# A change to a kernel

A Trainium2 kernel in Tile. Each change is traced through the code before it is run; then its result is given, and at the end why.

## The inputs

From the reference program:

~~~python
D_MODEL = 1024
BATCH = 1
SEQ = 2048
DEPTH = 1
DEC_BATCH = 8
DEC_SEQ = 16
PAST_LEN = 2048
CHUNK = 64
POOL_WIDTH = D_MODEL // 1
POOL_GROUPS = 4
POOL_GROUP_DIM = POOL_WIDTH // POOL_GROUPS
POOL_WINDOWS = (2, 4, 8, 16)
POOL_HIST = max(POOL_WINDOWS) - 1
SSD_WIDTH = D_MODEL
SSD_HEAD_DIM = 64
SSD_HEADS = SSD_WIDTH // SSD_HEAD_DIM
SSD_GROUPS = 2
SSD_HEADS_PER_GROUP = SSD_HEADS // SSD_GROUPS
SSD_STATE = 128
SSD_CONV = 4
SSD_CHUNK = CHUNK
CONV_DIM = SSD_WIDTH + 2 * SSD_GROUPS * SSD_STATE
MIX_WIDTH = POOL_WIDTH + SSD_WIDTH
D_IN_PROJ = POOL_WIDTH + SSD_WIDTH + CONV_DIM + SSD_HEADS
D_FF = 4 * D_MODEL
EPS = 1e-6
kernel_name = "hymba_pool_ssd_streaming_step"
~~~

The reference program's inputs, by name, type and shape:

~~~text
x_prompt: float32 [1, 2048, 1024]
x_sample: float32 [8, 16, 1024]
cache_pool: float32 [1, 8, 15, 1024]
cache_conv: float32 [1, 8, 3, 1536]
state_ssm: float32 [1, 8, 16, 64, 128]
c_prompt: float32 [1, 1024]
c_sample: float32 [8, 1024]
norm_mix_w: float32 [1, 1024]
norm_ffn_w: float32 [1, 1024]
w_ada: float32 [1, 1024, 6144]
b_ada: float32 [1, 6144]
w_in: float32 [1, 1024, 3600]
pool_w: float32 [1, 4, 256, 256]
pool_b: float32 [1, 4, 256]
pool_scale: float32 [1, 1024]
conv_w: float32 [1, 4, 1536]
conv_b: float32 [1, 1536]
dt_bias: float32 [1, 16]
a_log: float32 [1, 16]
d_skip: float32 [1, 16]
ssd_norm_w: float32 [1, 1024]
w_out: float32 [1, 2048, 1024]
w_ff1: float32 [1, 1024, 4096]
b_ff1: float32 [1, 4096]
w_ff2: float32 [1, 4096, 1024]
b_ff2: float32 [1, 1024]
final_norm_w: float32 [1024]
~~~

## The kernel

This version passes the check below. Parts that the changes do not touch are left out, as marked.

~~~python
from contextlib import ExitStack
import numpy as np
import concourse.bass as bass
import concourse.tile as tile
from concourse import mybir
from concourse._compat import with_exitstack
F32 = mybir.dt.float32
F32R = mybir.dt.float32r
I32 = mybir.dt.int32
AF = mybir.ActivationFunctionType
ALU = mybir.AluOpType
PSUM = bass.MemoryType.PSUM
DRAM = bass.MemoryType.DRAM
P = 128
D = 1024
KT = 8
SEQ = 2048
NB = 8
DS = 16
NTOK = SEQ + NB * DS
EPS = 1e-6
TBS = [384, 384, 384, 384, 384, 256]
OFFS = [sum(TBS[:i]) for i in range(len(TBS))]
LAST = len(TBS) - 1
LP = TBS[LAST] - NB * DS
SUPERS = [[0, 1], [2, 3], [4, 5]]
TM = max(TBS)
FBS = [364, 364, 364, 364, 360, 360]
# ... lines 29 to 34 stand in the diff
                  ("snw", 8), ("bf1", 32), ("bf2", 8), ("bada", 48), ("dsk", 8), ("dtb", 1), ("alog", 16)]:
    _V[_name] = (_n, _n + _w)
    _n += _w
NV = _n
_C = {}
NCP = 192
_n = 0
for _name, _w in [("ident", 128), ("pcor", 64), ("mcaus", 128), ("mblk", 128), ("mstr", 128), ("bcol", 8),
                  ("sel", 32), ("ada", 18), ("mrg", 2)]:
    _C[_name] = (_n, _n + _w)
    _n += _w
NCST = _n
def _consts():
    c = np.zeros((P, NCST), np.float32)
    i = np.arange(P)
    def put(name, v):
        lo, hi = _C[name]
        c[:, lo:hi] = v
    put("ident", np.eye(P))
    le = (i[:, None] <= i[None, :])
    put("mcaus", le)
    put("mblk", le & (i[:, None] // DS == i[None, :] // DS))
    put("mstr", i[:, None] // DS == i[None, :] // DS)
    put("bcol", i[:, None] // DS == np.arange(NB)[None, :])
    t = np.arange(16)
    put("pcor", np.concatenate([w / np.minimum(w, t + 1.0) for w in (2, 4, 8, 16)])[None, :])
    def halves(cols):
        return np.concatenate([(i[:, None] % 32 == cols[None, :]) & (i[:, None] // 64 == q) for q in range(2)], axis=1)
    put("sel", halves(np.arange(16)))
    put("ada", halves(np.arange(9)))
    put("mrg", halves(np.array([16])))
    return c
WPRIO = 220
SPRIO = -60
CPRIO = 300
CPRIO2 = 100
EAR = 4
QB = 1
SCRATCH = 1024
ABANK = "g"
XPRIO = 200
XPRIO1 = 60
GB = 4
XB = 6
HPRIO = 200
NBUF = 3
MG = 4
OFILL = 3
WRB = 4
# ... lines 84 to 89 stand in the diff
YB = 2
U0 = 4
NL = 2
REUSE = "tile"
@with_exitstack
def hymba_step(ctx: ExitStack, tc: tile.TileContext, a, o):
    nc = tc.nc
    V, S, T_, DQ = nc.vector, nc.scalar, nc.tensor, nc.sync
    cp = ctx.enter_context(tc.tile_pool(name="cp", bufs=1))
    wp = ctx.enter_context(tc.tile_pool(name="wp", bufs=3))
    dr = ctx.enter_context(tc.tile_pool(name="dr", bufs=1, space=DRAM))
    csp = cp.tile([P, NCP], F32, name="csp")
    vec = cp.tile([P, NV], F32, name="vec")
    sm = ctx.enter_context(tc.tile_pool(name="sm", bufs=2))
    phase = ExitStack()
    ps = ctx.enter_context(tc.tile_pool(name="psa", bufs=1, space=PSUM))
    hp = ctx.enter_context(tc.tile_pool(name="hp", bufs=1))
    ca = phase.enter_context(tc.tile_pool(name="ca", bufs=1))
    tp = phase.enter_context(tc.tile_pool(name="tpa", bufs=2))
    csa = ca.tile([P, NCST - NCP], F32, name="csa")
    cT = tp.tile([P, KT, 9], F32, tag="m", name="cT", bufs=3)
    with tc.high_priority(offset=CPRIO):
        DQ.dma_start(cT, a["cT"])
        DQ.dma_start(vec, a["vecs"])
    with tc.high_priority(offset=CPRIO2):
        DQ.dma_start(csp, a["cst"][:, 0:NCP])
        DQ.dma_start(csa, a["cst"][:, NCP:])
    def bank(pool, tag, bufs):
        return pool.tile([P, 512], F32, tag=tag, name=tag, bufs=bufs)
    def stage():
        return hp.tile([P, 15 + TM], F32, tag="x", name="x", bufs=XB)
    def htile(dt=F32R):
        return hp.tile([P, TM], dt, tag="h", name="h", bufs=32)
    def C(name, rows=P):
        lo, hi = _C[name]
        if hi <= NCP:
            return csp[0:rows, lo:hi]
        return csa[0:rows, lo - NCP:hi - NCP]
    def VC(name, i=0):
        lo, _ = _V[name]
        return vec[:, lo + i:lo + i + 1]
    def VS(name):
        lo, hi = _V[name]
        return vec[:, lo:hi]
# ... lines 134 to 137 left out
    A1 = cp.tile([P, KT, 9], F32, name="A1")
    g1b = cp.tile([P, KT, 9], F32, name="g1b")
    pbias = cp.tile([P, KT], F32, name="pbias")
    def wsplit(src, raw=None):
        with tc.high_priority(offset=WPRIO):
            raw = raw() if raw else wp.tile([P, 1024], F32, tag="wr", name="wr", bufs=WRB)
            DQ.dma_start(raw, src)
            wh = wp.tile([P, 1024], F32R, tag="wh", name="wh")
            S.copy(wh, raw)
            wl = wp.tile([P, 1024], F32R, tag="wl", name="wl")
            V.tensor_tensor(wl, raw, wh.bitcast(F32), op=ALU.subtract)
        return wh, wl
    def mm3(out, wh, wl, ah, al, start, stop, more=False):
        T_.matmul(out, lhsT=wh, rhs=ah, start=start, stop=False, skip_group_check=more)
        T_.matmul(out, lhsT=wh, rhs=al, start=False, stop=False, skip_group_check=more)
        T_.matmul(out, lhsT=wl, rhs=ah, start=False, stop=stop, skip_group_check=more)
# ... lines 154 to 158 left out
    S.activation(th0, cT, AF.Tanh, scale=0.5)
    V.scalar_tensor_tensor(th0, th0, 1.0, cT, op0=ALU.add, op1=ALU.mult)
    V.tensor_scalar(th0, th0, 0.5, None, op0=ALU.mult)
# ... lines 162 to 164 left out
    V.tensor_tensor(cs[:, :, 48], VS("pb"), cs[:, :, 16].bitcast(F32), op=ALU.subtract)
# ... lines 166 to 173 left out
    def ada_steps(js, raw=lambda i: None):
        pa = []
        def step(i, kk):
# ... lines 177 to 179 left out
            wh, wl = wsplit(a["wada"][js[i], :, kk * 1024:(kk + 1) * 1024], raw(kk))
# ... lines 181 to 184 left out
        def finish():
            p2 = rows_to_cols(pa[0], C("ada"))
            for i, j in enumerate(js):
                lo = _V["bada"][0] + 4 * j
# ... lines 189 to 191 left out
    def MOD(i, k):
        return mod[:, 8 * i + k, :]
    def rsqrt_diag(tp, acc, T, scale, epsval):
        n = -(-T // P)
        if T < n * P:
            V.memset(acc[:, T:n * P], 1.0)
        pn = bank(ps, "t", TB)
        for c in range(n):
            T_.matmul(pn[:, c:c + 1], lhsT=acc[:, c * P:(c + 1) * P], rhs=ones[:, 0:1], start=True, stop=True)
        v = sm.tile([P, 3], F32, tag="rv", name="v")
        V.tensor_scalar(v[:, :n], pn[:, :n], scale, epsval, op0=ALU.mult, op1=ALU.add)
        r = sm.tile([P, 3], F32, tag="rr", name="r")
        V.tensor_scalar(r[:, :n].bitcast(I32), v[:, :n].bitcast(I32), -0.5, float(0x5F3759DF), op0=ALU.mult, op1=ALU.add)
        t = sm.tile([P, 3], F32, tag="rt", name="t")
        r, t = r[:, :n], t[:, :n]
        V.tensor_tensor(t, r, r, op=ALU.mult)
        V.scalar_tensor_tensor(t, t, -0.5, v[:, :n], op0=ALU.mult, op1=ALU.mult)
        V.scalar_tensor_tensor(r, t, 1.5, r, op0=ALU.add, op1=ALU.mult)
        V.tensor_tensor(t, r, r, op=ALU.mult)
        V.tensor_tensor(t, t, v[:, :n], op=ALU.mult)
        w = sm.tile([P, 3], F32, tag="rw", name="w")[:, :n]
        V.tensor_scalar(w, t, 0.375, -1.25, op0=ALU.mult, op1=ALU.add)
        V.tensor_tensor(t, t, w, op=ALU.mult)
        V.scalar_tensor_tensor(r, t, 1.875, r, op0=ALU.add, op1=ALU.mult)
        dg = tp.tile([P, TM], F32, tag="n", name="dg", bufs=NBUF)
        V.tensor_tensor(dg[:, :n * P].rearrange("p (c i) -> p c i", c=n), ident.unsqueeze(1).broadcast_to([P, n, P]),
                        r.unsqueeze(2).broadcast_to([P, n, P]), op=ALU.mult)
        return dg
    def rsqrt_rows(tp, dg, T, tag="r", direct=False):
        pr = bank(ps, "t", TB)
        T_.matmul(pr[:, :T], lhsT=ones, rhs=dg[:, :T], start=True, stop=True)
        if direct:
            return pr
        rb = tp.tile([P, TM], F32, tag=tag, name="rb", bufs=2)
        S.copy(rb[:, :T], pr[:, :T])
        return rb
    def rsqrt_of(tp, acc, T, scale, epsval, tag="r", direct=False):
        return rsqrt_rows(tp, rsqrt_diag(tp, acc, T, scale, epsval), T, tag, direct)
    def sq_add(tp, acc, x, T, first):
        if first:
            S.activation(acc[:, :T], x, AF.Square)
        else:
            sq = tp.tile([P, TM], F32, tag="n", name="sq", bufs=NBUF)
            S.activation(sq[:, :T], x, AF.Square)
            V.tensor_tensor(acc[:, :T], acc[:, :T], sq[:, :T], op=ALU.add)
    def strm(col):
        return col[:, 1:9].unsqueeze(2).broadcast_to([P, NB, DS])
    def s3(ap):
        return ap.rearrange("p (b i) -> p b i", b=NB)
    def fdims(s):
        T = FBS[s]
        return T, FOFFS[s], s == FLAST, (FLP if s == FLAST else T)
    def dims(s):
        T = TBS[s]
        return T, OFFS[s], s == LAST, (LP if s == LAST else T)
    def affine(t, xk, r, dim, Ac, Bc):
        T, _, last, Tp = dim
        V.tensor_tensor(t, xk, r[:, :T], op=ALU.mult)
        S.activation(t[:, :Tp], t[:, :Tp], AF.Identity, scale=Ac[:, 0:1], bias=Bc[:, 0:1])
        if last:
            V.tensor_tensor(s3(t[:, Tp:T]), s3(t[:, Tp:T]), strm(Ac), op=ALU.mult)
            V.tensor_tensor(s3(t[:, Tp:T]), s3(t[:, Tp:T]), strm(Bc), op=ALU.add)
# ... lines 254 to 257 left out
        V.tensor_tensor(hL, t, hH.bitcast(F32), op=ALU.subtract)
# ... lines 259 to 265 left out
    def pool_tile(s, k, stage, swt, out):
        T, _, last, Tp = dims(s)
# ... lines 268 to 278 left out
        for src, nb, n, c0 in parts:
# ... lines 280 to 291 left out
    fill = []
    def filler(n):
        for _ in range(min(n, len(fill))):
            fill.pop(0)()
    def drain():
        while fill:
            filler(1)
    def merge_pool():
        pbk = bank(ps, "y", YB)
        for gg in range(2):
# ... lines 302 to 304 left out
            for g2 in range(2):
                g = 2 * gg + g2
                wh, wl = [], []
                for dt in range(2):
                    d = 2 * g + dt
                    raw = wp.tile([P, 1024], F32, tag="wr", name="wr", bufs=WRB)
                    DQ.dma_start(raw, a["wot"][d])
                    h = wp.tile([P, 1024], F32R, tag="wh", name="wh")
                    l = wp.tile([P, 1024], F32R, tag="wl", name="wl")
# ... lines 314 to 335 left out
    def phase_a(xp):
# ... lines 337 to 361 left out
        def load_x(s, k):
            T, t0, last, Tp = dims(s)
            x = stage()
            DQ.dma_start(x[:, :T], a["xT"][:, k, t0:t0 + T])
            return x[:, :T]
        def first_x(s, tag):
            T, t0, last, Tp = dims(s)
            xs = []
# ... lines 370 to 375 left out
        def norm_r(s, xs=None):
            T = TBS[s]
            acc = tp.tile([P, TM], F32, tag="xa", name="acc", bufs=1)
# ... lines 379 to 381 left out
        def norm_h(s, r, xs=None):
# ... lines 383 to 390 left out
        def conv_tile(s, m, pg, dst):
            T, _, last, Tp = dims(s)
# ... lines 393 to 396 left out
            acc = xp.tile([P, TM], F32, tag="cv", name="acc", bufs=3)
# ... lines 398 to 401 left out
            if last:
                xs = xp.tile([P, NB, 19], F32, tag="xs", name="xs", bufs=2)
# ... lines 404 to 412 left out
        def dt_part(sup, pg):
# ... lines 414 to 419 left out
            else:
                for j in range(2):
                    hs = slice(64 * j, 64 * j + 64)
# ... lines 423 to 498 left out
        def ssd(s, j, g, xc, bc, zz, Qt, dec):
            T, _, last, Tp = dims(s)
# ... lines 501 to 506 left out
            for c in range(nch):
# ... lines 508 to 514 left out
                pc = bank(ps, "t", TB)
# ... lines 516 to 564 left out
                u2 = xp.tile([P, 4, P], F32, tag="u2", name="u2", bufs=2)
# ... lines 566 to 568 left out
                u1 = xp.tile([P, 4, P], F32, tag="u2", name="u1", bufs=2)
# ... lines 570 to 572 left out
            keep = {}
            def squares():
                keep["acc"] = tp.tile([P, TM], F32, tag="n", name="acc", bufs=NBUF)
                for q in range(4):
                    sq_add(tp, keep["acc"], zz[:, q, :T], T, q == 0)
            def diag():
                keep["dg"] = rsqrt_diag(tp, keep["acc"], T, 1.0 / 512, 4 * EPS)
# ... lines 580 to 585 left out
        def u_out(s, m, pg):
            T, _, last, Tp = dims(s)
# ... lines 588 to 598 left out
        def super_a(sup, h, nxt, mg):
            def inproj(ms):
                ws = [(wdt, wdt) if m is None else wsplit(a["win"][m]) for m in ms]
                for j, s in enumerate(sup):
                    T = TBS[s]
                    for m, (wh, wl) in zip(ms, ws):
                        if m is None:
                            pd = bank(ps, "g", GB) if j == 0 else pd
# ... lines 607 to 612 left out
                        pg = bank(ps, "g", GB)
                        for k in range(KT):
                            sl = slice(k * P, (k + 1) * P)
                            mm3(pg[:, :T], wh[:, sl], wl[:, sl], h[j][k][0][:, :T], h[j][k][1][:, :T], k == 0, k == 7)
                        yield j, s, m, pg
            if not nxt:
                fill.extend(lambda s=s, k=k: early_pool(s, k) for s in SUPERS[0] for k in range(KT))
            rows = None
            nr = []
            for g in range(2):
                xc = [xp.tile([P, 4, TM], F32, tag="xc", name="xc", bufs=2) for _ in sup]
                bc = [xp.tile([P, 2, TM], F32, tag="bc", name="bc", bufs=2) for _ in sup]
                zz = [xp.tile([P, 4, TM], F32, tag="zz", name="zz", bufs=2) for _ in sup]
# ... lines 626 to 628 left out
                for gi, ms in enumerate(groups):
                    if g == 1 and nxt and gi == 1:
                        nr = [norm_r(s) for s in nxt]
                    if g == 0 and gi == MG and mg:
                        mg.pop()()
                    for j, s, m, pg in inproj(ms):
                        if m is None:
                            rows = dt_part(sup, pg)
                        else:
                            dst = bc[j][:, (m - 8) // 2, :TBS[s]] if m >= 8 else xc[j][:, m - 4 * g, :TBS[s]]
                            conv_tile(s, m, pg, dst)
                p0 = tc.cur_priority
                for q in range(4):
                    for j, s, m, pg in inproj([12 + 4 * g + q]):
                        T = TBS[s]
                        th = xp.tile([P, TM], F32, tag="cv", name="th", bufs=3)
                        S.activation(th[:, :T], pg[:, :T], AF.Tanh, scale=0.5)
                        V.scalar_tensor_tensor(zz[j][:, q, :T], th[:, :T], 1.0, pg[:, :T], op0=ALU.add, op1=ALU.mult)
                        filler(AFILL)
                later = []
                with tc.high_priority(offset=max(tc.cur_priority - p0, 0) + SPRIO):
                    for j, s in enumerate(sup):
                        later += ssd(s, j, g, xc[j], bc[j], zz[j], *rows)
                fill[0:0] = later
                us = [[20 + q] for q in (range(U0, 8 - NL) if g else range(U0))]
                if g:
                    us.append(list(range(28 - NL, 28)))
                for ms in us:
                    for j, s, m, pg in inproj(ms):
                        u_out(s, m - 20, pg)
                        filler(AFILL)
            if not nxt:
                drain()
            with tc.high_priority(offset=HPRIO):
                return [norm_h(s, r) for s, r in zip(nxt, nr)]
        x0 = [first_x(s, tag) for s, tag in zip(SUPERS[0], ("xc", "zz"))]
        nr = [norm_r(SUPERS[0][0], x0[0])]
        def early(kk):
            if kk % EAR:
                return lambda: xp.tile([P, 1024], F32, tag="E", name="wr", bufs=EB)
        for q in range(2):
            for fn in ada_steps((q, q + 2), early):
                fn()
            ks = slice(4 * q, 4 * q + 4)
            V.scalar_tensor_tensor(A1[:, ks], mod[:, 8 + 4 * q:12 + 4 * q, :], 1.0,
                                   VS("nmw")[:, ks].unsqueeze(2).broadcast_to([P, 4, 9]), op0=ALU.add, op1=ALU.mult)
        h = [norm_h(SUPERS[0][0], nr[0], x0[0])]
        h.append(norm_h(SUPERS[0][1], norm_r(SUPERS[0][1], x0[1]), x0[1]))
        mg = [merge_pool]
        for j in range(4, 12, 2):
            fill.extend(ada_steps((j, j + 1)))
        for i, sup in enumerate(SUPERS):
            h = super_a(sup, h, SUPERS[i + 1] if i + 1 < len(SUPERS) else [], mg)
        DQ.dma_start(o["convp"], HC)
        DQ.dma_start(o["convs"], hcs)
    with tc.tile_pool(name="xp", bufs=1) as xp:
        phase_a(xp)
    phase.close()
    V.scalar_tensor_tensor(A1, mod[:, 32:40, :], 1.0, VS("nfw").unsqueeze(2).broadcast_to([P, KT, 9]),
                           op0=ALU.add, op1=ALU.mult)
    V.tensor_tensor(g1b, mod[:, 16:24, :], pbias.unsqueeze(2).broadcast_to([P, KT, 9]), op=ALU.mult)
    g2b = cp.tile([P, KT, 9], F32, name="g2b")
# ... lines 691 to 706 stand in the diff
        return bank(ps, "y", YB) if turn[0] % 3 == 0 else bank(ps, "g", GB)
    def split(raw, T, hi, lo):
        S.copy(hi[:, :T], raw)
        V.tensor_tensor(lo[:, :T], raw, hi[:, :T].bitcast(F32), op=ALU.subtract)
    def pairs(sup, cls):
        return [[(qt(cls, F32R), qt(cls, F32R)) for _ in range(KT)] for _ in sup]
    def in_pool(sup, cls):
        res = pairs(sup, cls)
        def one(j, s, k):
            hi, lo = res[j][k]
            split(pool_tile(s, k, stage, swt, tmp), TBS[s], hi, lo)
        fill.extend(lambda j=j, s=s, k=k: one(j, s, k) for j, s in enumerate(sup) for k in range(KT))
        return res
    def in_mem(sup, cls, src):
        res = pairs(sup, cls)
        def one(j, s, k):
            T = TBS[s]
            hi, lo = res[j][k]
            raw = stage()
            DQ.dma_start(raw[:, :T], src[s][k])
            split(raw[:, :T], T, hi, lo)
        fill.extend(lambda j=j, s=s, k=k: one(j, s, k) for j, s in enumerate(sup) for k in range(KT))
        return res
    def out_proj(sup, pin, yin, ms):
        for m in ms:
            wo = wsplit(a["wob"][m])
            wc = wsplit(wcD[m].rearrange("p k c -> p (k c)"))
            for j, s in enumerate(sup):
                T, t0, last, Tp = dims(s)
                x1 = stage()
                DQ.dma_start(x1[:, :T], a["xT"][:, m, t0:t0 + T])
                pg = obank()
                for k in range(2 * KT):
                    wh, wl = wo if k < KT else wc
                    ah, al = yin[j][k] if k < KT else pin[j][k - KT]
                    sl = slice((k % KT) * P, (k % KT + 1) * P)
                    mm3(pg[:, :T], wh[:, sl], wl[:, sl], ah[:, :T], al[:, :T], k == 0, k == 2 * KT - 1)
                t = tmp()
                G, Gb = MOD(2, m), g1b[:, m, :]
                S.activation(t[:, :Tp], pg[:, :Tp], AF.Identity, scale=G[:, 0:1], bias=Gb[:, 0:1])
                if last:
                    V.scalar_tensor_tensor(s3(t[:, Tp:T]), s3(pg[:, Tp:T]), pbias[:, m:m + 1], strm(G), op0=ALU.add, op1=ALU.mult)
# ... lines 749 to 763 stand in the diff
            if b < e:
                DQ.dma_start(dst[:, b - t0:e - t0], xD[s][k][:, b - lo:e - lo])
    def load_r(sup):
        accs, rs = [None] * len(sup), [None] * len(sup)
        def one(j, s, k):
            T, t0, last, Tp = fdims(s)
            if k == 0:
                accs[j] = tp2.tile([P, TM], F32, tag="n", name="acc", bufs=NBUF)
            x = stage()
            xcols(x, k, t0, T)
            sq_add(tp2, accs[j], x[:, :T], T, k == 0)
            if k == KT - 1:
                def diag():
                    rs[j] = rsqrt_diag(tp2, accs[j], T, 1.0 / D, EPS)
                def rows():
                    rs[j] = rsqrt_rows(tp2, rs[j], T)
# ... lines 780 to 942 stand in the diff
    yin1 = in_mem(SUPERS[1], "c1", yD)
    drain()
    pin2 = in_pool(SUPERS[2], "c0")
    out_proj(SUPERS[1], pin1, yin1, range(8))
    drain()
# ... lines 948 to 978 stand in the diff
    "convp": (P, 12, 3),
    "ssmp": (P, 1024),
    "pools": (P, KT, NB, 15),
    "convs": (P, 12, NB, 3),
    "ssms": (NB, P, 1024),
}
def _layout(inp):
    g = {k: np.asarray(v) for k, v in inp.items()}
    f = {}
    def cols(v):
        return np.ascontiguousarray(v.reshape(-1, P).T)
    x = np.concatenate([g["x_prompt"][0], g["x_sample"].reshape(NB * DS, D)], axis=0)
    f["xT"] = x.T.reshape(KT, P, NTOK).transpose(1, 0, 2)
    c = np.concatenate([g["c_prompt"], g["c_sample"]], axis=0)
    f["cT"] = c.T.reshape(KT, P, 9).transpose(1, 0, 2)
    f["wada"] = g["w_ada"][0].reshape(KT, P, 12, 512).transpose(2, 1, 0, 3).reshape(12, P, 4096)
    def mtiles(w):
        k, m = w.shape[0] // P, w.shape[1] // P
        return w.reshape(k, P, m, P).transpose(2, 1, 0, 3).reshape(m, P, k * P)
    w = g["w_in"][0]
    f["win"] = mtiles(np.concatenate([w[:, 2048:3584], w[:, 1024:2048], w[:, 0:1024]], axis=1))
    f["wdt"] = w[:, 3584:3600].reshape(KT, P, 16).transpose(1, 0, 2)
# ... lines 1001 to 1008 stand in the diff
        cols(g["norm_mix_w"][0]), cols(g["norm_ffn_w"][0]), cols(g["final_norm_w"]),
        *[cols(g["conv_w"][0][q]) for q in range(4)], cols(g["conv_b"][0]),
        cols(g["pool_b"][0].reshape(-1)), cols(g["pool_scale"][0]), cols(g["ssd_norm_w"][0]),
        cols(g["b_ff1"][0]), cols(g["b_ff2"][0]), cols(g["b_ada"][0]),
        cols(np.repeat(g["d_skip"][0], 64)), dtb, np.repeat(g["a_log"][0][None, :], P, axis=0)], axis=1)
    f["h0"] = g["state_ssm"][0].transpose(0, 3, 1, 2).reshape(NB, P, 1024)
    f["hpool"] = g["cache_pool"][0].transpose(2, 0, 1).reshape(KT, P, NB, 15).transpose(1, 0, 2, 3)
    f["hconv"] = g["cache_conv"][0].transpose(2, 0, 1).reshape(12, P, NB, 3).transpose(1, 0, 2, 3)
    f["cst"] = _consts()
    return {k: np.ascontiguousarray(v) for k, v in f.items()}
def kernel(**inputs):
    import concourse.bacc as _bacc
    from concourse.bass_utils import run_bass_kernel_spmd as _run
    arrays = _layout(inputs)
# ... lines 1023 to 1027 left out
    res = _run(nc, [arrays], core_ids=[0]).results[0]
    g = {k: np.asarray(res[k + "_o"]) for k in _OUTS}
    y = g["yT"].transpose(1, 0, 2).reshape(D, NTOK).T
    yp = np.ascontiguousarray(y[:SEQ])[None]
    ys = np.ascontiguousarray(y[SEQ:]).reshape(NB, DS, D)
    poolp = np.ascontiguousarray(g["poolp"].transpose(2, 1, 0)).reshape(1, 1, 15, D)
    convp = np.ascontiguousarray(g["convp"].transpose(2, 1, 0)).reshape(1, 1, 3, 1536)
    ssmp = np.ascontiguousarray(g["ssmp"].reshape(P, 16, 64).transpose(1, 2, 0))[None, None]
    pools = np.ascontiguousarray(g["pools"].transpose(2, 3, 1, 0)).reshape(1, NB, 15, D)
    convs = np.ascontiguousarray(g["convs"].transpose(2, 3, 1, 0)).reshape(1, NB, 3, 1536)
    ssms = np.ascontiguousarray(g["ssms"].reshape(NB, P, 16, 64).transpose(0, 2, 3, 1))[None]
    return yp, ys, poolp, convp, ssmp, pools, convs, ssms
~~~

## The check

Each version is built for the chip and then run in the instruction-level simulator with its race detector on. The run must end, and the outputs must be finite and agree with the reference within bounds. A version can fail by a data race, a semaphore race, a deadlock, NaN or inf, wrong values, a read of memory that it has not written, or a refusal by the build. The simulator fills memory that was never written with NaN and refuses most reads of bytes that still belong to an earlier tile. Tile gives a tile its slot at its first write; tiles of one tag take their slots in the order in which the code first writes them, while other ready work may be reordered; a deadlock over slots is found when the kernel is built. The race detector takes semaphore waits and drains, with what follows from them, as order. Queue order serves between TensorE's matmuls and transposes, except in the row-tile case below; on another engine it does not order a compute instruction's write after an earlier compute instruction's read, whatever the distance. It also counts as data races, when nothing orders them, two engines on one PSUM bank and 32-partition quadrant, reads included; two matmuls from different row tiles of one tiling mode into one bank and quadrant; and two Pool instructions in which different Q7 cores both read or both write the same 16 partitions, the cores being counted from each operand's start partition. A wait on an engine's compute instruction covers its earlier compute instructions. Most reads of SBUF or PSUM bytes last written under another tensor's name are refused, padding included.

## Change 1, to the kernel above

~~~diff
--- before.py
+++ after.py
@@ -29,6 +29,7 @@
 FOFFS = [sum(FBS[:i]) for i in range(len(FBS))]
 FLAST = len(FBS) - 1
 FLP = FBS[FLAST] - NB * DS
+TF = max(FBS)
 _V = {}
 _n = 0
 for _name, _w in [("nmw", 8), ("nfw", 8), ("fnw", 8), ("cw", 48), ("cb", 12), ("pb", 8), ("psc", 8),
@@ -84,6 +85,7 @@
 EB = 4
 YPRIO = 0
 FPRIO = 100
+F2PRIO = 300
 TPRIO = 0
 AFILL = 2
 TB = 2
@@ -691,16 +693,21 @@
     V.tensor_tensor(g2b, mod[:, 40:48, :], VS("bf2").unsqueeze(2).broadcast_to([P, KT, 9]), op=ALU.mult)
     def region(name):
         return ctx.enter_context(tc.tile_pool(name=name, bufs=1, reuse_waits=REUSE))
-    cls_pool = {c: region(c) for c in ("c0", "c2")}
+    def right(stack, name):
+        return stack.enter_context(tc.tile_pool(name=name, bufs=1, side="right", reuse_waits=REUSE))
+    cstack, ostack = ExitStack(), ExitStack()
+    cls_pool = {c: right(cstack, c) for c in ("c0", "c2")}
     tp2 = region("tpb")
+    pp = region("pp")
+    to = ostack.enter_context(tc.tile_pool(name="to", bufs=1, reuse_waits=REUSE))
     def qt(cls, dt=F32):
         if cls == "c1":
             return htile(dt)
         return cls_pool[cls].tile([P, TM], dt, tag=cls, name=cls, bufs=32)
     def tmp():
-        return tp2.tile([P, TM], F32, tag="m", name="m", bufs=3)
+        return to.tile([P, TM], F32, tag="m", name="m", bufs=3)
     def swt():
-        return tp2.tile([P, 15 + TM], F32, tag="sw", name="sw", bufs=2)
+        return to.tile([P, 15 + TM], F32, tag="sw", name="sw", bufs=2)
     turn = [0]
     def obank():
         turn[0] += 1
@@ -749,15 +756,52 @@
                 V.tensor_tensor(x1[:, :T], x1[:, :T], t[:, :T], op=ALU.add)
                 DQ.dma_start(xD[s][m], x1[:, :T])
                 filler(OFILL)
-    sD = [dr.tile([P, 4, 512], F32, name=f"sD{u}") for u in range(16)]
-    def combine(pool, u, half):
+    HOPS = ("b11", "t3", "t1", "t2", "t4", "b22", "b21")
+    sD = {w: [dr.tile([P, 4, 512], F32, name=f"sD{w}{u}") for u in range(16)] for w in ("wf1", "wf2")}
+    fD = [[dr.tile([7, P, FBS[sup[0]]], F32, name=f"fD{sup[0]}_{u}") for u in range(16)] for sup in SUPERS]
+    def combine(w, u, half):
         hs = slice(256 * half, 256 * half + 256)
-        w = pool.tile([P, 4, 256], F32, tag="pp", name="pp", bufs=1)
-        for i in range(2):
-            nc.gpsimd.dma_start(w[:, 2 * i:2 * i + 2], a["wf1"][2 * u + i].rearrange("p (b x) -> p b x", b=2)[:, :, hs])
+        t = pp.tile([P, 4, 256], F32, tag="pp", name="pp", bufs=1)
+        nc.gpsimd.dma_start(t, a[w][u][:, :, hs])
         for out, x, y, op in ((3, 2, 3, ALU.add), (2, 0, 2, ALU.subtract), (0, 3, 0, ALU.subtract), (1, 1, 0, ALU.subtract)):
-            nc.gpsimd.tensor_tensor(w[:, out], w[:, x], w[:, y], op=op)
-        nc.gpsimd.dma_start(sD[u][:, :, hs], w)
+            nc.gpsimd.tensor_tensor(t[:, out], t[:, x], t[:, y], op=op)
+        nc.gpsimd.dma_start(sD[w][u][:, :, hs], t)
+    def wset(w, u):
+        raw, sums = a[w][u], sD[w][u]
+        return {"b11": raw[:, 0], "t3": sums[:, 2], "t1": sums[:, 3], "t2": sums[:, 0],
+                "t4": raw[:, 3], "b22": sums[:, 1], "b21": raw[:, 1]}
+    def wpair(pool_lo, *srcs):
+        n = 512 * len(srcs)
+        with tc.high_priority(offset=WPRIO):
+            raw = wp.tile([P, 1024], F32, tag="wr", name="wr", bufs=WRB)
+            for i, src in enumerate(srcs):
+                DQ.dma_start(raw[:, 512 * i:512 * i + 512], src)
+            wh = wp.tile([P, 1024], F32R, tag="wh", name="wh")
+            S.copy(wh[:, :n], raw[:, :n])
+            wl = wp.tile([P, 1024], F32R, tag="wl", name="wl")
+            eng = nc.gpsimd if pool_lo else V
+            eng.tensor_tensor(wl[:, :n], raw[:, :n], wh[:, :n].bitcast(F32), op=ALU.subtract)
+        return [(wh[:, 512 * i:512 * i + 512], wl[:, 512 * i:512 * i + 512]) for i in range(len(srcs))]
+    def products(w, u, hs, T, after, pool_lo=()):
+        src = wset(w, u)
+        ws = {}
+        banks = {}
+        for i, n in enumerate(HOPS):
+            if i % 2 == 0:
+                names = HOPS[i:i + 2]
+                ws.update(zip(names, wpair(i // 2 in pool_lo, *(src[x] for x in names))))
+            b = {"b11": "a", "t2": "a", "t3": "c", "t4": "c", "t1": "b", "b22": "b", "b21": "d"}[n]
+            more = b in banks
+            if not more:
+                banks[b] = obank()
+            out = banks[b][:, :T]
+            wh, wl = ws[n]
+            for q in range(4):
+                sl = slice(q * P, (q + 1) * P)
+                hi, lo = hs[n][q]
+                mm3(out, wh[:, sl], wl[:, sl], hi[:, :T], lo[:, :T], q == 0 and not more, q == 3, more)
+            after(n, out)
+            filler(1)
     def xcols(dst, k, t0, T):
         for s, (lo, n) in enumerate(zip(OFFS, TBS)):
             b, e = max(t0, lo), min(t0 + T, lo + n)
@@ -780,163 +824,185 @@
                 fill[0:0] = [diag, rows]
         fill.extend(lambda j=j, s=s, k=k: one(j, s, k) for j, s in enumerate(sup) for k in range(KT))
         return rs
-    HOPS = ("b11", "t3", "t1", "t2", "b21", "t4", "b22")
-    def load_h(sup, rs):
+    def hraw(sup, rs, k, j):
+        s = sup[j]
+        T = FBS[s]
+        x = stage()
+        xcols(x, k, fdims(s)[1], T)
+        affine(x[:, :T], x[:, :T], rs[j], fdims(s), A1[:, k, :], MOD(3, k))
+        return x[:, :T]
+    def hput(hs, cls, n, q, raw, T):
+        hi, lo = qt(cls, F32R), qt(cls, F32R)
+        S.copy(hi[:, :T], raw)
+        V.tensor_tensor(lo[:, :T], raw, hi[:, :T].bitcast(F32), op=ALU.subtract)
+        hs[n][q] = (hi, lo)
+    def load_h(sup, rs, cls, temp, first):
         T = FBS[sup[0]]
         hs = {n: [None] * 4 for n in HOPS}
-        def put(n, q, raw):
-            cls = "c2" if n in ("b11", "t3", "t1") else "c1"
-            hi, lo = qt(cls, F32R), qt(cls, F32R)
+        keep = {}
+        def early(q):
+            b11, b12, b22 = hraw(sup, rs, q, 0), hraw(sup, rs, q, 1), hraw(sup, rs, q + 4, 1)
+            hput(hs, cls, "b11", q, b11, T)
+            t1 = temp()[:, :T]
+            V.tensor_tensor(t1, b12, b11, op=ALU.subtract)
+            V.tensor_tensor(b12, b22, b12, op=ALU.subtract)
+            hput(hs, cls, "t3", q, b12, T)
+            hput(hs, cls, "t1", q, t1, T)
+            V.tensor_tensor(t1, b22, t1, op=ALU.subtract)
+            hput(hs, cls, "t2", q, t1, T)
+            if not first:
+                b21 = hraw(sup, rs, q + 4, 0)
+                V.tensor_tensor(b21, b21, t1, op=ALU.subtract)
+                hput(hs, "c1", "t4", q, b21, T)
+        def t4(q):
+            keep[q] = hraw(sup, rs, q + 4, 0)
+            t = temp()[:, :T]
+            hi, lo = hs["t2"][q]
+            V.tensor_tensor(t, keep[q], hi[:, :T].bitcast(F32), op=ALU.subtract)
+            V.tensor_tensor(t, t, lo[:, :T].bitcast(F32), op=ALU.subtract)
+            hput(hs, "c1", "t4", q, t, T)
+        def late(n, q):
+            x = keep.pop(q, None) if n == "b21" else None
+            if x is None:
+                x = hraw(sup, rs, q + 4, 1 if n == "b22" else 0)
+            hput(hs, "c1", n, q, x, T)
+        fill.extend(lambda q=q: early(q) for q in range(4))
+        rest = []
+        if first:
+            rest += [lambda q=q: t4(q) for q in range(4)]
+        rest += [lambda n=n, q=q: late(n, q) for n in (("b21", "b22") if first else ("b22", "b21")) for q in range(4)]
+        return hs, rest
+    def ff1_unit(n, sup, hs, u):
+        T = FBS[sup[0]]
+        m0, m1 = 2 * u, 2 * u + 1
+        e = {}
+        def ev():
+            return fe.tile([P, TF], F32, tag="e", name="e", bufs=9)[:, :T]
+        def put(name, c):
+            S.activation(c, c, AF.Relu)
+            S.activation(c, c, AF.Square)
+            e[name] = c
+        def spill(name, c):
+            DQ.dma_start(fD[n][u][HOPS.index(name)], c)
+        def sub(out, x, y):
+            nc.gpsimd.tensor_tensor(out, x, y, op=ALU.subtract)
+        def after(name, pg):
+            if name == "b11":
+                e["c11"] = ev()
+                S.activation(e["c11"], pg, AF.Identity, bias=VC("bf1", m0))
+            elif name == "t3":
+                e["v"] = ev()
+                S.activation(e["v"], pg, AF.Identity, bias=VC("bf1", m1))
+            elif name == "t1":
+                V.tensor_tensor(e["v"], e["v"], pg, op=ALU.add)
+            elif name == "t2":
+                e["u"] = ev()
+                S.copy(e["u"], pg)
+                V.tensor_tensor(e["v"], e["v"], e["u"], op=ALU.add)
+                put("b22", e["v"])
+                spill("b22", e["b22"])
+            elif name == "t4":
+                c = ev()
+                V.scalar_tensor_tensor(c, pg, VC("bf1", m1), e["u"], op0=ALU.add, op1=ALU.add)
+                put("b21", c)
+                spill("b21", c)
+            elif name == "b22":
+                c = e["u"]
+                V.scalar_tensor_tensor(c, pg, VC("bf1", m0), c, op0=ALU.add, op1=ALU.add)
+                put("b12", c)
+            else:
+                c = e["c11"]
+                V.tensor_tensor(c, c, pg, op=ALU.add)
+                put("b11", c)
+                spill("b11", c)
+                t1, t2, t4 = (stage()[:, :T] for _ in range(3))
+                sub(t1, e["b12"], e["b11"])
+                spill("t1", t1)
+                sub(t2, e["b22"], t1)
+                spill("t2", t2)
+                sub(e["b12"], e["b22"], e["b12"])
+                spill("t3", e["b12"])
+                sub(t4, e["b21"], t2)
+                spill("t4", t4)
+        products("wf1", u, hs, T, after)
+    nop = [0]
+    def optile():
+        i = nop[0] % 85
+        nop[0] += 1
+        if 53 <= i:
+            return htile()
+        return (opa if i < 33 else opb).tile([P, TF], F32R, tag="op", name="op", bufs=33 if i < 33 else 20)
+    nac = [0]
+    def actile(T):
+        i = nac[0] % 22
+        nac[0] += 1
+        if i < 9:
+            return fe.tile([P, TF], F32, tag="e", name="e", bufs=9)[:, :T]
+        return opb.tile([P, TF], F32, tag="ac", name="ac", bufs=13)[:, :T]
+    def load_f(n, c, T):
+        hs = {x: [None] * 4 for x in HOPS}
+        def one(x, q):
+            lo, hi = optile(), optile()
+            raw = lo[:, :T].bitcast(F32)
+            DQ.dma_start(raw, fD[n][4 * c + q][HOPS.index(x)])
             S.copy(hi[:, :T], raw)
             V.tensor_tensor(lo[:, :T], raw, hi[:, :T].bitcast(F32), op=ALU.subtract)
-            hs[n][q] = (hi, lo)
-        def raws(q):
-            res = []
-            for k in (q, q + 4):
-                for j, s in enumerate(sup):
-                    x = stage()
-                    xcols(x, k, fdims(s)[1], T)
-                    affine(x[:, :T], x[:, :T], rs[j], fdims(s), A1[:, k, :], MOD(3, k))
-                    res.append(x[:, :T])
-            return res
-        def one(q):
-            b11, b12, b21, b22 = raws(q)
-            put("b11", q, b11)
-            t1 = tmp()[:, :T]
-            V.tensor_tensor(t1, b12, b11, op=ALU.subtract)
-            V.tensor_tensor(b12, b22, b12, op=ALU.subtract)
-            put("t3", q, b12)
-            put("t1", q, t1)
-            V.tensor_tensor(t1, b22, t1, op=ALU.subtract)
-            put("t2", q, t1)
-            put("b21", q, b21)
-            V.tensor_tensor(t1, b21, t1, op=ALU.subtract)
-            put("t4", q, t1)
-            put("b22", q, b22)
-        fill.extend(lambda q=q: one(q) for q in range(4))
-        return hs
-    def load_x(sup):
-        xs = [[None] * KT for _ in sup]
-        def one(j, s, k):
-            T, t0, last, Tp = fdims(s)
-            x1 = xs[j][k] = qt("c2" if j else "c0")
-            xcols(x1, k, t0, T)
-            S.activation(x1[:, :Tp], x1[:, :Tp], AF.Identity, bias=g2b[:, k, 0:1])
-            if last:
-                V.tensor_tensor(s3(x1[:, Tp:T]), s3(x1[:, Tp:T]), strm(g2b[:, k, :]), op=ALU.add)
-        fill.extend(lambda j=j, s=s, k=k: one(j, s, k) for k in range(KT) for j, s in enumerate(sup))
-        return xs
-    def wpair(*srcs):
-        n = 512 * len(srcs)
-        with tc.high_priority(offset=WPRIO):
-            raw = wp.tile([P, 1024], F32, tag="wr", name="wr", bufs=WRB)
-            for i, src in enumerate(srcs):
-                DQ.dma_start(raw[:, 512 * i:512 * i + 512], src)
-            wh = wp.tile([P, 1024], F32R, tag="wh", name="wh")
-            S.copy(wh[:, :n], raw[:, :n])
-            wl = wp.tile([P, 1024], F32R, tag="wl", name="wl")
-            V.tensor_tensor(wl[:, :n], raw[:, :n], wh[:, :n].bitcast(F32), op=ALU.subtract)
-        return [(wh[:, 512 * i:512 * i + 512], wl[:, 512 * i:512 * i + 512]) for i in range(len(srcs))]
-    def ff1_unit(sup, hs, u, cls):
+            hs[x][q] = (hi, lo)
+        return hs, [lambda x=x, q=q: one(x, q) for x in HOPS for q in range(4)]
+    def residual(x, pgs, s, m, acc):
+        T, t0, last, Tp = fdims(s)
+        x1 = stage()
+        xcols(x1, m, t0, T)
+        G, B = MOD(5, m), g2b[:, m, :]
+        S.activation(x1[:, :Tp], x1[:, :Tp], AF.Identity, bias=B[:, 0:1])
+        V.scalar_tensor_tensor(x[:, :Tp], x[:, :Tp], G[:, 0:1], x1[:, :Tp], op0=ALU.mult, op1=ALU.add)
+        if last:
+            V.tensor_tensor(s3(x[:, Tp:T]), s3(x[:, Tp:T]), strm(G), op=ALU.mult)
+            V.tensor_tensor(s3(x1[:, Tp:T]), s3(x1[:, Tp:T]), strm(B), op=ALU.add)
+            V.tensor_tensor(x[:, Tp:T], x[:, Tp:T], x1[:, Tp:T], op=ALU.add)
+        sq_add(tp2, acc[0], x[:, :T], T, not acc[1])
+        acc[1] = True
+    def ff2_unit(sup, hs, c, mp, A, accs):
         T = FBS[sup[0]]
-        m0, m1 = 2 * u, 2 * u + 1
-        def prod(out, w, n, more=False):
-            for q in range(4):
-                sl = slice(q * P, (q + 1) * P)
-                hi, lo = hs[n][q]
-                mm3(out[:, :T], w[0][:, sl], w[1][:, sl], hi[:, :T], lo[:, :T], q == 0 and not more, q == 3, more)
-        def ev():
-            return fe.tile([P, TM], F32, tag="e", name="e", bufs=6)[:, :T]
-        def put(j, q, c):
-            fh, fl = qt(cls, F32R), qt(cls, F32R)
-            S.activation(c, c, AF.Relu)
-            S.activation(c, c, AF.Square)
-            S.copy(fh[:, :T], c)
-            V.tensor_tensor(fl[:, :T], c, fh[:, :T].bitcast(F32), op=ALU.subtract)
-            f[j][q] = (fh, fl)
-        f = [[None] * 2 for _ in sup]
-        s2, s4, s3_, s1 = (sD[u][:, i] for i in range(4))
-        a11, a12, a22 = a["wf1"][m0][:, 0:512], a["wf1"][m0][:, 512:], a["wf1"][m1][:, 512:]
-        pa, pc, pb, pd = (bank(ps, "g", GB) for _ in range(4))
-        wa11, ws3 = wpair(a11, s3_)
-        prod(pa, wa11, "b11")
-        c11 = ev()
-        S.activation(c11, pa[:, :T], AF.Identity, bias=VC("bf1", m0))
-        prod(pc, ws3, "t3")
-        ws1, ws2 = wpair(s1, s2)
-        prod(pb, ws1, "t1")
-        prod(pa, ws2, "t2", True)
-        u2 = ev()
-        S.copy(u2, pa[:, :T])
-        wa12, wa22 = wpair(a12, a22)
-        prod(pd, wa12, "b21")
-        v = ev()
-        V.tensor_tensor(v, u2, pc[:, :T], op=ALU.add)
-        V.scalar_tensor_tensor(v, pb[:, :T], VC("bf1", m1), v, op0=ALU.add, op1=ALU.add)
-        V.tensor_tensor(c11, c11, pd[:, :T], op=ALU.add)
-        prod(pc, wa22, "t4", True)
-        ws4, = wpair(s4)
-        prod(pb, ws4, "b22", True)
-        put(0, 0, c11)
-        put(1, 1, v)
-        c21 = ev()
-        V.scalar_tensor_tensor(c21, pc[:, :T], VC("bf1", m1), u2, op0=ALU.add, op1=ALU.add)
-        put(0, 1, c21)
-        V.scalar_tensor_tensor(u2, pb[:, :T], VC("bf1", m0), u2, op0=ALU.add, op1=ALU.add)
-        put(1, 0, u2)
-        return f
-    def ff2(sup, xs, i, f, fin=False):
-        def tile_m(wt, j, s, m, acc):
-            wh, wl = wt
-            mm = m % 2
-            T, t0, last, Tp = fdims(s)
-            x1 = xs[j][m]
-            pg = obank()
-            for k in range(4):
-                sl = slice(k * 256 + mm * P, k * 256 + mm * P + P)
-                mm3(pg[:, :T], wh[:, sl], wl[:, sl], f[j][k][0][:, :T], f[j][k][1][:, :T], k == 0, k == 3)
-            G = MOD(5, m)
-            V.scalar_tensor_tensor(x1[:, :Tp], pg[:, :Tp], G[:, 0:1], x1[:, :Tp], op0=ALU.mult, op1=ALU.add)
-            if last:
-                t = tmp()
-                V.tensor_tensor(s3(t[:, Tp:T]), s3(pg[:, Tp:T]), strm(G), op=ALU.mult)
-                V.tensor_tensor(x1[:, Tp:T], x1[:, Tp:T], t[:, Tp:T], op=ALU.add)
-            if acc is not None:
-                sq_add(tp2, acc, x1[:, :T], T, m == 0)
-            filler(1)
-        if not fin:
-            for mp in range(4):
-                wt = wsplit(a["wf2"][i, mp])
-                for mm in range(2):
-                    for j, s in enumerate(sup):
-                        tile_m(wt, j, s, 2 * mp + mm, None)
-            return
-        rs = []
-        for j, s in enumerate(sup):
-            T, t0, last, Tp = fdims(s)
-            acc = tp2.tile([P, TM], F32, tag="n", name="acc", bufs=NBUF)
-            for mp in range(4):
-                wt = wsplit(a["wf2"][i, mp])
-                for mm in range(2):
-                    tile_m(wt, j, s, 2 * mp + mm, acc)
-            rs.append(rsqrt_of(tp2, acc, T, 1.0 / D, EPS, direct=s == FLAST))
-        for j, s in reversed(list(enumerate(sup))):
-            T, t0, last, Tp = fdims(s)
-            with tc.high_priority(offset=TPRIO if j else 0):
-                for k in range(KT):
-                    x1 = xs[j][k]
-                    V.scalar_tensor_tensor(x1[:, :T], x1[:, :T], VC("fnw", k), rs[j][:, :T], op0=ALU.mult, op1=ALU.mult)
-                    DQ.dma_start(o["yT"][:, k, t0:t0 + T], x1[:, :T])
+        def into(key, pg):
+            if key in A:
+                V.tensor_tensor(A[key], A[key], pg, op=ALU.add)
+            else:
+                A[key] = actile(T)
+                S.copy(A[key], pg)
+        keys = {"b11": "c11", "t3": "c22", "t1": "c22", "t2": "u", "t4": "c21", "b22": "c12", "b21": "c11"}
+        def done(key, j, i):
+            if key != "c11":
+                V.tensor_tensor(A[key], A[key], A["u"], op=ALU.add)
+            residual(A[key], None, sup[j], 2 * mp + i, accs[j])
+        def after(name, pg):
+            into(keys[name], pg)
+            if c == 3 and name in ("t2", "t4", "b22", "b21"):
+                key = {"t2": "c22", "t4": "c21", "b22": "c12", "b21": "c11"}[name]
+                done(key, int(key[2]) - 1, int(key[1]) - 1)
+        products("wf2", 4 * c + mp, hs, T, after, (1, 3))
+    def final(sup, xs, accs):
+        rs = [None] * len(sup)
+        def diag(j):
+            rs[j] = rsqrt_diag(tp2, accs[j][0], FBS[sup[j]], 1.0 / D, EPS)
+        def rows(j):
+            rs[j] = rsqrt_rows(tp2, rs[j], FBS[sup[j]], direct=sup[j] == FLAST)
+        def out(j, k):
+            T, t0, last, Tp = fdims(sup[j])
+            x = xs[k // 2][f"c{k % 2 + 1}{j + 1}"]
+            V.scalar_tensor_tensor(x, x, VC("fnw", k), rs[j][:, :T], op0=ALU.mult, op1=ALU.mult)
+            DQ.dma_start(o["yT"][:, k, t0:t0 + T], x)
+        js = range(len(sup))
+        return [lambda j=j: diag(j) for j in js] + [lambda j=j: rows(j) for j in js] + \
+               [lambda j=j, k=k: out(j, k) for k in range(KT) for j in js]
     yin = in_mem(SUPERS[0], "c1", yD)
     with tc.high_priority(offset=YPRIO):
         drain()
     pin = in_mem(SUPERS[0], "c0", pD)
     drain()
-    pstack = ExitStack()
-    pp = pstack.enter_context(tc.tile_pool(name="pp", bufs=1))
     for u in range(16):
         for half in range(2):
-            combine(pp, u, half)
+            combine("wf1", u, half)
     pin1 = in_pool(SUPERS[1], "c2")
     out_proj(SUPERS[0], pin, yin, range(8))
     drain()
@@ -948,31 +1014,65 @@
     yin2 = in_mem(SUPERS[2], "c1", yD)
     drain()
     rs = load_r(SUPERS[0])
-    out_proj(SUPERS[2], pin2, yin2, range(8))
+    out_proj(SUPERS[2], pin2, yin2, range(6))
     drain()
-    hs = load_h(SUPERS[0], rs)
+    hs, rest = load_h(SUPERS[0], rs, "c2", tmp, True)
+    out_proj(SUPERS[2], pin2, yin2, range(6, 8))
+    drain()
     with tc.high_priority(offset=FPRIO):
-        drain()
-    pstack.close()
+        for fn in rest:
+            fn()
+    ostack.close()
     fe = region("fe")
+    def etmp():
+        return fe.tile([P, TF], F32, tag="e", name="e", bufs=9)
     for n, sup in enumerate(SUPERS):
         nxt = SUPERS[n + 1] if n + 1 < len(SUPERS) else []
-        xs = load_x(sup)
+        for u in range(16):
+            if n < 2:
+                combine("wf2", 8 * n + u // 2, u % 2)
+            if u == 5 and nxt:
+                rs = load_r(nxt)
+            if u == 9:
+                drain()
+                if nxt:
+                    hn, rest = load_h(nxt, rs, "c2" if n % 2 else "c0", etmp, False)
+            ff1_unit(n, sup, hs, u)
         drain()
-        f = {}
-        for u in range(16):
-            f[u] = ff1_unit(sup, hs, u, "c1" if u == 15 else "c0")
-            if u >= 2 and u % 2 == 0 and u < 14 or u == 15:
-                for i in ([u // 2 - 1] if u < 15 else [6, 7]):
-                    if i == 4 and nxt:
-                        rs = load_r(nxt)
-                    if i == 6:
-                        drain()
-                        if nxt:
-                            hs = load_h(nxt, rs)
-                    fi = [f[2 * i][j] + f[2 * i + 1][j] for j in range(len(sup))]
-                    ff2(sup, xs, i, fi, i == 7)
-        drain()
+        if nxt:
+            with tc.high_priority(offset=FPRIO):
+                for fn in rest:
+                    fn()
+            hs = hn
+    cstack.close()
+    opa, opb = right(ctx, "opa"), right(ctx, "opb")
+    hs, rest = load_f(0, 0, FBS[0])
+    with tc.high_priority(offset=F2PRIO):
+        for fn in rest:
+            fn()
+    for n, sup in enumerate(SUPERS):
+        T = FBS[sup[0]]
+        A = [{} for _ in range(4)]
+        accs = None
+        for c in range(4):
+            nxt = (n, c + 1) if c < 3 else (n + 1, 0)
+            if nxt[0] < 3:
+                hn, rest = load_f(*nxt, FBS[SUPERS[nxt[0]][0]])
+                fill.extend(rest)
+            if c == 3:
+                accs = [[tp2.tile([P, TM], F32, tag="n", name="acc", bufs=NBUF), False] for _ in sup]
+            for mp in range(4):
+                ff2_unit(sup, hs, c, mp, A[mp], accs)
+            if c < 3:
+                drain()
+            hs = hn
+        fin = final(sup, A, accs)
+        if n < 2:
+            drain()
+            fill[0:0] = fin
+        else:
+            for fn in fin:
+                fn()
 _OUTS = {
     "yT": (P, KT, NTOK),
     "poolp": (P, KT, 15),
@@ -1001,8 +1101,8 @@
     f["poolw"] = g["pool_w"][0].transpose(0, 2, 1).reshape(4, 2, P, 256).transpose(2, 0, 1, 3).reshape(P, 2048)
     f["wot"] = g["w_out"][0][0:D].reshape(KT, P, D)
     f["wob"] = mtiles(g["w_out"][0][D:])
-    f["wf1"] = mtiles(g["w_ff1"][0])
-    f["wf2"] = g["w_ff2"][0].reshape(8, 4, P, 4, 256).transpose(0, 3, 2, 1, 4).reshape(8, 4, P, 1024)
+    f["wf1"] = g["w_ff1"][0].reshape(2, 4, P, 16, 2, P).transpose(3, 2, 4, 0, 1, 5).reshape(16, P, 4, 512)
+    f["wf2"] = g["w_ff2"][0].reshape(4, 4, 2, P, 4, 2, P).transpose(0, 4, 3, 5, 2, 1, 6).reshape(16, P, 4, 512)
     dtb = np.zeros((P, 1), np.float32)
     dtb[0:16, 0] = dtb[64:80, 0] = g["dt_bias"][0]
     f["vecs"] = np.concatenate([
~~~

### Trace

1. Hunks in order.
   - `TF = max(FBS)` = 364 and `F2PRIO = 300` are added.
   - Pools: c0 and c2 move to the right side under `cstack`. `tpb`, `pp` and then `to` (tags m, sw) are on the left.
   - `combine` serves wf1 and wf2. `sD` becomes two lists, and DRAM `fD` [7,P,T] is added, 16 per super.
   - `products` is new, and `wpair` moves up and gains `pool_lo`. `products` runs seven products over four `obank()` banks.
   - `load_h` is split into early and late parts.
   - `ff1_unit` spills to `fD`. `load_f`, `optile` (85 positions) and `actile` (22 positions) feed `ff2_unit`.
   - `residual` and `final` are new. The driver runs all FF1 before all FF2.
   - `_layout` repacks wf1 and wf2.

2. Weight layout. wf1 is reshaped (kb, q, p, u, mi, c) and transposed to (u, p, mi, kb, q, c). Slots 0..3 are therefore A11, A12, A21, A22, and the 512 columns are (q, c). wf2 goes from (c, uu, kb, p, mp, mi, col) to (c, mp, p, mi, kb, uu, col), so its unit is `4 * c + mp` and its K tile is 8c+2uu+kb. FF1 unit u produces tiles 2u and 2u+1, and `fD[n][4 * c + q]` reads exactly those.

3. `combine`: out 3 = A21+A22 = S1; out 2 = A11−A21 = S3; out 0 = S1−A11 = S2; out 1 = A12−S2 = S4. `wset` maps t1→3, t3→2, t2→0, b22→1, and raw b11→0, b21→1, t4→3. The in-place operands cover the same partitions, so each Q7 core rereads only its own. For wf2 the indices 8n+u//2 reach 0..7 at n=0 and 8..15 at n=1, so all 16 are written before FF2.

4. Are the products combined correctly? Bank a holds P1, then P1+P6. Bank c holds P7, then P7+P4. Bank b holds P5, then P5+P3. Bank d holds P2. With t4 = b21−t2 the sign is positive. FF1: v = P7+bias+P5+u = C22; C21 = bank c+u; C12 = bank b+u; C11 = P1+P2. FF2 uses the same keys; `done` adds `A["u"]` to all but c11, and u is complete at c=3 because `into` precedes `done`. `key[1]` is the row and `key[2]` the column, matching `xs[k // 2][f"c{k % 2 + 1}{j + 1}"]`. The algebra holds.

5. PSUM flags. The first user of a bank starts at q==0. The second has `more` true, hence start=False everywhere. The Trainium skill's PSUM page says a matmul without first_mm adds where the bit is set, and the first group set those columns. A bank tile is one whole bank, so no other first_mm intervenes. The read between the groups (`S.activation(e["c11"], pg, ...)`) goes through the same tile, so it is ordered before t2's write. Every Vector instruction has only one PSUM tensor input.

6. PSUM slots. Tags g 4, y 2 and t 2 make 8 banks. Four consecutive `obank()` calls take at most two y. Each release depends only on products earlier in the code, so no cycle arises.

7. `load_h` slots. c2 takes b11, t3, t1, t2: 4×4×2 = 32 of 32. It was free after pin1, while `out_proj(..., range(6, 8))` still reads c0 and c1. The first `rest` takes 24 of c1, after out_proj. At n=0 `hn` takes c0 (32) and t4 takes 8 of c1: 24+8 = 32, exactly full. The 16 late tiles are first written after unit 15 in the code, so they wait on finished readers. n=1 swaps c0 and c2 with the same sums. `keep` holds 4 stage tiles out of 6, and the b21 items release them first.

8. `e` tag in FF1. A unit takes four (c11, v, u, c21) and `early` takes one temporary, against 9. Stage: three per unit, four per early, each set closed before the next. `tmp` after `ostack.close()`? Later calls pass `etmp`, and `residual` uses `stage()`, so the closed pool is not touched.

9. `load_f` slots. A chunk takes 56 of 85 positions. During a chunk 29 more can be placed; tile s+85+k needs tile s+k to be free. For s+0 that is after unit mp=3's b11 product, while item 15 is popped in unit mp=2. Could it block that unit? Its instructions feed only the next chunk, and the blocked tags (op, h) are not needed by the rest of the current one. Both orders follow HOPS, so the wait resolves.

10. `actile`. A super takes 20 of 22. In n=1, tiles 20 and 21 are free ac slots. Tile 22 (u, tag e) takes the slot of old tile 2 or 7, both u, already dead. Tile 23 takes the other. Tile 24, at b22, needs out(0,0), popped by t4's filler: products 1..4 popped diag, diag, rows, rows, and product 5 popped out(0,0). Tiles 25..30 follow further outs: before tile 30 all nine e slots have been released in code order. ac tiles 31..39 have 12, 17, 9 and later eight outs. There is no deadlock here.

11. Tag n (3 slots). accs[1] and accs[0] are written at t2 and t4 of c=3, and one sq is live at a time. diag 0 takes the sq slot; diag 1 takes acc 0's slot after its matmuls. The pad columns 364..383 are written by `V.memset(acc[:, T:n * P], 1.0)`.

12. `fD` coverage. b22, b21, b11, t1, t2, t3 and t4 are all spilled. t3 is spilled from `e["b12"]` after it becomes b22−b12, and t1 was computed before that. Both blocks of a super have the same T. `raw` is a bitcast of `lo`, filled by DMA and then overwritten as F32R by Vector before any matmul, under the same tensor name.

13. GpSimd writes an F32R `wl` when `pool_lo` holds. Every operand is SBUF, so the ban on PSUM is met. The Trainium skill does not say whether this engine may round to float32r.

14. Space. Old peak parts: wp 40960, x 9600, h 49152, c0+c2 98304, tpb 15488, fe 9216 = 222720. New FF1 peak: 40960+9600+49152+98304+7680+4096+9×1472 (13248) = 223040, which is 320 bytes more. 224 KiB less `SCRATCH` 1024 is about 228,200, leaving about 5,150 for cp and sm. Visible cp: csp 768, vec 896, A1, g1b and g2b 864, pbias 32; mod about 1728, ones about 512; sm 256, giving about 5056. The hidden allocations leave this open, though it appears to fit. FF2: 66×1472 = 97152, under 98304.

15. Pool order. On the left `to` is on top when it closes, and `fe` follows. On the right c2 and c0 close before opa and opb open. A high-priority `load_f(0, 0)` is ready only after the releases of tiles it overlays.

16. Weighing. No certain fault was found. The remaining risks are the few hundred bytes at the FF1 peak, the F32R output on GpSimd and the DMA into a bitcast F32R tile. The riskiest new access is reuse of accumulator slots across supers, closed by `fill[0:0] = fin`, which puts the outs ahead of the loads. The forecast is a pass, with a build refusal as the main alternative.

Verdict before the run: it passes the check (chance of passing: 75 in 100).

### Result

The version passed the check. It also gave the right result on a Trainium2 chip.

## Why change 1 passed

A near version read memory that it had not written, or went out of bounds:

~~~text
RuntimeError: Attempt to read data for sbuf tensor acc_25622 (id: 4107) accessed memory that's potentially conflicting with
  - acc_19360 (line 815, id: 3118)
~~~

From that version to this one:

~~~diff
--- before.py
+++ after.py
@@ -961,5 +961,6 @@
             V.tensor_tensor(s3(x1[:, Tp:T]), s3(x1[:, Tp:T]), strm(B), op=ALU.add)
             V.tensor_tensor(x[:, Tp:T], x[:, Tp:T], x1[:, Tp:T], op=ALU.add)
-        sq_add(tp2, acc, x[:, :T], T, m == 0)
+        sq_add(tp2, acc[0], x[:, :T], T, not acc[1])
+        acc[1] = True
     def ff2_unit(sup, hs, c, mp, A, accs):
         T = FBS[sup[0]]
@@ -984,5 +985,5 @@
         rs = [None] * len(sup)
         def diag(j):
-            rs[j] = rsqrt_diag(tp2, accs[j], FBS[sup[j]], 1.0 / D, EPS)
+            rs[j] = rsqrt_diag(tp2, accs[j][0], FBS[sup[j]], 1.0 / D, EPS)
         def rows(j):
             rs[j] = rsqrt_rows(tp2, rs[j], FBS[sup[j]], direct=sup[j] == FLAST)
@@ -1060,5 +1061,5 @@
                 fill.extend(rest)
             if c == 3:
-                accs = [tp2.tile([P, TM], F32, tag="n", name="acc", bufs=NBUF) for _ in sup]
+                accs = [[tp2.tile([P, TM], F32, tag="n", name="acc", bufs=NBUF), False] for _ in sup]
             for mp in range(4):
                 ff2_unit(sup, hs, c, mp, A[mp], accs)
~~~

The place most easily broken is the first write of each FF2 square accumulator. `done` runs in the order t2, t4, b22, b21, with keys c22, c21, c12, c11. At c = 3, mp = 0 the first residual for j = 1 has m = 1, and so has the first for j = 0; m = 0 comes second in both. The near version passed `m == 0` as `first`, so `sq_add` took its else branch and `V.tensor_tensor(acc[:, :T], acc[:, :T], sq[:, :T], op=ALU.add)` read an accumulator that nothing had written. Its slot of tag "n" still held an older tile's bytes. The message names exactly such a pair, `acc_25622` reading over `acc_19360`; the older tile is likely an accumulator from `load_r`. Even without the refusal, the later m = 0 call would have overwritten the m = 1 square.

Here `sq_add(tp2, acc[0], x[:, :T], T, not acc[1])` followed by `acc[1] = True` makes the first call in code order the `S.activation(acc[:, :T], x, AF.Square)` write, whichever m it carries. Each `accs` entry starts as `False` at every c = 3, so each super begins afresh. The deciding rule, that a tile's SBUF or PSUM bytes must be written under its own name before most reads of them, is the check's, and the message shows it enforced.

The trace in hindsight. The forecast was right, but no step tests the line that decides the case. Step 11 records "accs[1] and accs[0] are written at t2 and t4" and stops before asking whether that first write is a plain write; `not acc[1]` is never examined. Step 16 names accumulator slots across supers as the riskiest access instead.

Step 11 is false in "The pad columns 364..383": in SUPERS[2] T is 360, so the memset covers 360..383. Step 9's "item 15 is popped in unit mp=2" holds only where the loads are alone in `fill`: at c = 0 of n = 1 and n = 2 the 20 `fin` items come first, so 28 fillers reach only eight loads and item 15 is popped by the `drain()` after unit mp=3, which is also after the b11 product it waits for. The other numbers recount as stated.

The pass settles step 14's open space sum, which rested on left-out allocations, and, with the chip result, step 13's F32R output on GpSimd and step 12's DMA into a bitcast tile.

To carry over. When a change reorders the outputs that feed a running sum, list the calls in their new order and check that the initialising write is tied to the first call, not to an index such as `m == 0`.
